# A change to a kernel

A Trainium2 kernel in raw Bass. Each change is traced through the code before it is run; then its result is given, and at the end why.

## The inputs

From the reference program:

~~~python
D_MODEL = 1024
BATCH = 1
SEQ = 512
DEPTH = 2
N_MIXERS = 2
N_RET_LAYERS = (DEPTH + 1) // 2
N_DSA_LAYERS = DEPTH // 2
D_FF = 2816
RMS_EPS = 1e-6
RET_HEADS = 4
RET_DK = D_MODEL // RET_HEADS
RET_DV = 2 * RET_DK
RET_CHUNK = 128
ROT_BASE = 10000.0
RET_IN = 2 * RET_HEADS * RET_DK + 2 * RET_HEADS * RET_DV
DSA_HEADS = 8
DSA_HEAD_DIM = D_MODEL // DSA_HEADS
DSA_Q_RANK = 256
DSA_KV_RANK = 256
IDX_HEADS = 8
IDX_DIM = 64
TOPK_MAX = 256
Q_BLOCK = 128
DSA_IN = DSA_Q_RANK + DSA_KV_RANK + IDX_DIM + IDX_HEADS
kernel_name = 'hybrid_retention_dsa_macaron'
_drawn_inputs = setup_inputs
def setup_inputs(seed: int = 0) -> dict:
    key = jax.random.key(seed)
    ks = iter(jax.random.split(key, 32))
    def w(shape, fan_in):
        return jax.random.normal(next(ks), shape, jnp.float32) * (fan_in ** -0.5)
    def gain(shape):
        return 1.0 + 0.02 * jax.random.normal(next(ks), shape, jnp.float32)
    NR, ND = N_RET_LAYERS, N_DSA_LAYERS
    return {
        'x': jax.random.normal(next(ks), (BATCH, SEQ, D_MODEL), jnp.float32),
        'norm_ffn1': gain((DEPTH, D_MODEL)),
        'w_ffn1_in': w((DEPTH, D_MODEL, 2 * D_FF), D_MODEL),
        'w_ffn1_out': w((DEPTH, D_FF, D_MODEL), D_FF),
        'norm_mix': gain((DEPTH, D_MODEL)),
        'norm_ffn2': gain((DEPTH, D_MODEL)),
        'w_ffn2_in': w((DEPTH, D_MODEL, 2 * D_FF), D_MODEL),
        'w_ffn2_out': w((DEPTH, D_FF, D_MODEL), D_FF),
        'ret_w_in': w((NR, D_MODEL, RET_IN), D_MODEL),
        'ret_w_out': w((NR, RET_HEADS * RET_DV, D_MODEL), RET_HEADS * RET_DV),
        'dsa_w_in': w((ND, D_MODEL, DSA_IN), D_MODEL),
        'dsa_q_norm': gain((ND, DSA_Q_RANK)),
        'dsa_kv_norm': gain((ND, DSA_KV_RANK)),
        'dsa_w_uq': w((ND, DSA_Q_RANK, DSA_HEADS * DSA_HEAD_DIM), DSA_Q_RANK),
        'dsa_w_qidx': w((ND, DSA_Q_RANK, IDX_HEADS * IDX_DIM), DSA_Q_RANK),
        'dsa_kidx_g': gain((ND, IDX_DIM)),
        'dsa_kidx_b': 0.02 * jax.random.normal(next(ks), (ND, IDX_DIM), jnp.float32),
        'dsa_w_uk': w((ND, DSA_KV_RANK, DSA_HEADS, DSA_HEAD_DIM), DSA_KV_RANK),
        'dsa_w_uv': w((ND, DSA_KV_RANK, DSA_HEADS, DSA_HEAD_DIM), DSA_KV_RANK),
        'dsa_w_out': w((ND, DSA_HEADS * DSA_HEAD_DIM, D_MODEL), DSA_HEADS * DSA_HEAD_DIM),
        'final_norm': gain((D_MODEL,)),
    }
def setup_inputs(seed=0):
    import zlib
    import numpy as np
    out = dict(_drawn_inputs(seed))
    spreads = {}
    factors = {'norm_ffn1': 3.043,
     'norm_ffn2': 4.071,
     'dsa_q_norm': 5.059,
     'dsa_kv_norm': 8.0,
     'dsa_kidx_g': 5.427,
     'dsa_kidx_b': 5.04,
     'final_norm': 2.95}
    for name, (base, spread) in spreads.items():
        noise = np.random.default_rng([zlib.crc32(name.encode()), seed]).standard_normal(out[name].shape)
        drawn = base * np.exp(spread * noise) if base else spread * noise
        out[name] = __import__('jax').numpy.asarray(drawn.astype(out[name].dtype))
    for name, factor in factors.items():
        out[name] = (out[name] * factor).astype(out[name].dtype)
    return out
~~~

## The kernel

This version passes the check below. Parts that the changes do not touch are left out, as marked.

~~~python
from contextlib import ExitStack
import numpy as np
import concourse.bass as bass
from concourse import mybir
P = 128
D_MODEL, SEQ, D_FF = 1024, 512, 2816
EPS = 1e-6
CHUNKS = D_MODEL // P
BLOCKS = SEQ // P
FF_TILES = D_FF // P
RET_HEADS, RET_DK, RET_DV = 4, 256, 512
ROT_BASE = 10000.0
RET_TILES = RET_HEADS * RET_DV // P
V_TILES = RET_DV // P
HEADS, HEAD_DIM = 8, 128
RANK = 256
IDX_HEADS, IDX_DIM = 8, 64
IDX_COLS = IDX_DIM + IDX_HEADS
TOP_K = min(256, SEQ // 4)
MASKED, TAKEN = -3.0e38, -3.4e38
UNSELECTED = -1.0e37
UNIT = 2048
HALF_TILES = FF_TILES // 2
OUT_UNIT = HALF_TILES * P
FFN_IN_UNITS, FFN_OUT_UNITS = FF_TILES, 2 * CHUNKS
FFN_UNITS = FFN_IN_UNITS + FFN_OUT_UNITS
RET_HEAD_UNITS = 6
RET_IN_UNITS, RET_OUT_UNITS = RET_HEADS * RET_HEAD_UNITS, CHUNKS
DSA_OUT_UNITS = 4
DSA_SIZES = [UNIT, CHUNKS * IDX_COLS, UNIT // 2, UNIT // 2, RANK // P * IDX_HEADS * IDX_DIM] \
    + [UNIT] * (3 + DSA_OUT_UNITS)
DSA_UNITS = len(DSA_SIZES)
assert DSA_UNITS % 2 == 0
SUBLAYERS = ("ffn", "ret", "ffn", "ffn", "dsa", "ffn")
UNITS_OF = {"ffn": FFN_UNITS, "ret": RET_IN_UNITS + RET_OUT_UNITS, "dsa": DSA_UNITS}
FIRST_UNIT = [sum(UNITS_OF[k] for k in SUBLAYERS[:s]) for s in range(len(SUBLAYERS) + 1)]
TILES_OF = {"ffn": FF_TILES, "ret": RET_TILES, "dsa": 0}
FIRST_TILE = [sum(TILES_OF[k] for k in SUBLAYERS[:s]) for s in range(len(SUBLAYERS) + 1)]
STATS = []
for _s, _kind in enumerate(SUBLAYERS):
    STATS.append(("norm", _s))
    if _kind == "ret":
        STATS += [("head", h) for h in range(RET_HEADS)]
STATS.append(("norm", len(SUBLAYERS)))
POOL_CHUNKS = CHUNKS // 2
FP32, FP32R = mybir.dt.float32, mybir.dt.float32r
ALU = mybir.AluOpType
ACT = mybir.ActivationFunctionType
def stat_count(which):
    return STATS.index(which) + 1
def broadcast_count(which):
    dsa = ("norm", SUBLAYERS.index("dsa"))
    return len([w for w in STATS[:stat_count(which)] if w != dsa])
def square_ops(which):
    if which == ("norm", 0):
        return 2 + 2 * POOL_CHUNKS
    return {"norm": 1 + 2 * CHUNKS, "head": V_TILES - 1}[which[0]]
def squares_before(which):
    return sum(square_ops(w) for w in STATS[:STATS.index(which)])
def hybrid_trunk_kernel(nc, x_in, w_ffn_in, w_ffn_out, w_ret_in, w_ret_out, w_dsa, w_dsa_idx,
                        gains_in, rotary_in, decay_in, out):
    with ExitStack() as ctx:
        build(nc, ctx, x_in, w_ffn_in, w_ffn_out, w_ret_in, w_ret_out, w_dsa, w_dsa_idx,
              gains_in, rotary_in, decay_in, out)
def build(nc, ctx, x_in, w_ffn_in, w_ffn_out, w_ret_in, w_ret_out, w_dsa, w_dsa_idx,
          gains_in, rotary_in, decay_in, out):
    top = (nc.sbuf_base + 63) // 64 * 64
    def place(name, width, dtype=FP32):
        nonlocal top
        t = nc.alloc_sbuf_tensor_at(name, [P, width], dtype, offset=top)
        top += (4 * width + 31) // 32 * 32
        return t
    x_res = place("x_res", CHUNKS * SEQ)
    xn_hi = place("xn_hi", CHUNKS * SEQ, FP32R)
    xn_lo = place("xn_lo", CHUNKS * SEQ, FP32R)
    w_raw = [place(f"w_raw{n}", UNIT) for n in range(2)]
    w_hi = [place(f"w_hi{n}", UNIT, FP32R) for n in range(2)]
    w_lo = [place(f"w_lo{n}", UNIT, FP32R) for n in range(2)]
    temp_at = top
    temp = place("temp", 4 * SEQ)
    r_norm = place("r_norm", SEQ)
    square = place("square", SEQ)
    square_sum = place("square_sum", SEQ)
    identity = place("identity", P)
    ones = place("ones", P)
    diagonal = place("diagonal", SEQ)
    GAINS = 7 * CHUNKS + 6
    gains = place("gains", GAINS)
    minus_half = place("minus_half", 16)
    mean_sq = place("mean_sq", BLOCKS)
    r_col = place("r_col", BLOCKS)
    head_r_col = place("head_r_col", BLOCKS)
    arena = top
    gated_hi = place("gated_hi", FF_TILES * SEQ, FP32R)
    gated_lo = place("gated_lo", FF_TILES * SEQ, FP32R)
    rot_cos = place("rot_cos", SEQ)
    rot_sin = place("rot_sin", SEQ)
    decay = place("decay", SEQ)
    after_tables = top
    top = arena
    ret_hi = place("ret_hi", RET_TILES * SEQ, FP32R)
    ret_lo = place("ret_lo", RET_TILES * SEQ, FP32R)
    q_rot = place("q_rot", 2 * SEQ)
    k_rot = place("k_rot", 2 * SEQ)
    v_tok = place("v_tok", BLOCKS * RET_DV)
    from_key = [sum(SEQ - P * i for i in range(j)) for j in range(BLOCKS + 1)]
    to_query = [sum(P * (i + 1) for i in range(b)) for b in range(BLOCKS + 1)]
    scores = place("scores", from_key[BLOCKS])
    r_head = place("r_head", SEQ)
    assert top <= arena + 8 * FF_TILES * SEQ
    top = arena
    q_heads = place("q_heads", HEADS * SEQ)
    o_hi = nc.alloc_sbuf_tensor_at("o_hi", [P, HEADS * SEQ], FP32R, offset=arena)
    k_heads = place("k_heads", HEADS * SEQ)
    v_at = top
    v_heads = place("v_heads", BLOCKS * D_MODEL)
    latents = nc.alloc_sbuf_tensor_at("latents", [P, 2 * BLOCKS * RANK], FP32, offset=v_at)
    o_lo = nc.alloc_sbuf_tensor_at("o_lo", [P, HEADS * SEQ], FP32R, offset=top)
    latent_hi = [place(f"latent_hi{n}", SEQ, FP32R) for n in range(4)]
    latent_lo = [place(f"latent_lo{n}", SEQ, FP32R) for n in range(4)]
    k_idx = place("k_idx", SEQ)
    q_idx = place("q_idx", IDX_HEADS * IDX_DIM // P * SEQ)
    idx_scores = place("idx_scores", to_query[BLOCKS])
    select_bias = place("select_bias", to_query[BLOCKS])
    probs_t = [place(f"probs_t{n}", SEQ) for n in range(3)]
    k_tok = place("k_tok", BLOCKS * IDX_DIM)
    k_twice = place("k_twice", BLOCKS * P)
    idx_w = place("idx_w", BLOCKS * IDX_HEADS)
    k_mean = place("k_mean", BLOCKS)
    sum_sq = place("sum_sq", 3 * BLOCKS)
    mean_sq3 = place("mean_sq3", 3 * BLOCKS)
    r_col3 = place("r_col3", 3 * BLOCKS)
    best8 = place("best8", 8)
    minus_max = place("minus_max", 4)
    row_sum = place("row_sum", 4)
    row_inv = place("row_inv", 4)
    bank = [ctx.enter_context(nc.psum_tensor(f"bank{n}", [P, SEQ], FP32)) for n in range(8)]
    def sem(name):
        return ctx.enter_context(nc.semaphore(name))
    x_loaded = [sem(f"x_loaded{n}") for n in range(CHUNKS // 2)]
    gains_loaded, rotary_loaded = sem("gains_loaded"), sem("rotary_loaded")
    gate0_loaded = sem("gate0_loaded")
    gate0_hi_made, gate0_lo_made = sem("gate0_hi_made"), sem("gate0_lo_made")
    x_squared, x_squares_added = sem("x_squared"), sem("x_squares_added")
    decay_loaded, decay_reloaded = sem("decay_loaded"), sem("decay_reloaded")
    raw_loaded = [sem(f"raw_loaded{n}") for n in range(2)]
    w_hi_made, w_lo_made = sem("w_hi_made"), sem("w_lo_made")
    unit_done = sem("unit_done")
    half_done = sem("half_done")
    x_updated = sem("x_updated")
    xn_hi_made, xn_lo_made = sem("xn_hi_made"), sem("xn_lo_made")
    squares_done = sem("squares_done")
    stat_done = sem("stat_done")
    mean_done = sem("mean_done")
    r_col_done = sem("r_col_done")
    diagonal_done = sem("diagonal_done")
    broadcast_done = sem("broadcast_done")
    r_ready = sem("r_ready")
    temp_filled = sem("temp_filled")
    silu_done = sem("silu_done")
    gated_done = sem("gated_done")
    gated_hi_made, gated_lo_made = sem("gated_hi_made"), sem("gated_lo_made")
    vector_step = sem("vector_step")
    rotary_scaled = sem("rotary_scaled")
    qk_done, qk_rotated = sem("qk_done"), sem("qk_rotated")
    v_scaled = sem("v_scaled")
    scores_done, scores_decayed = sem("scores_done"), sem("scores_decayed")
    ret_out_done = sem("ret_out_done")
    ret_squared = sem("ret_squared")
    consts_made = sem("consts_made")
    latents_copied, latents_squared, latents_scaled = (
        sem("latents_copied"), sem("latents_squared"), sem("latents_scaled"))
    idx_done = sem("idx_done")
    k_copied, k_centred, k_squared, k_scaled = (
        sem("k_copied"), sem("k_centred"), sem("k_squared"), sem("k_scaled"))
    mean3_done, r_col3_done = sem("mean3_done"), sem("r_col3_done")
    latents_turned, k_turned = sem("latents_turned"), sem("k_turned")
    latent_hi_made, latent_lo_made, k_idx_made = (
        sem("latent_hi_made"), sem("latent_lo_made"), sem("k_idx_made"))
    q_idx_done, q_idx_copied = sem("q_idx_done"), sem("q_idx_copied")
    dots_done, relu_done, weighted = sem("dots_done"), sem("relu_done"), sem("weighted")
    causal_done, bias_made = sem("causal_done"), sem("bias_made")
    proj_done, proj_copied = sem("proj_done"), sem("proj_copied")
    logits_done, max_done, exp_done, probs_done = (
        sem("logits_done"), sem("max_done"), sem("exp_done"), sem("probs_done"))
    probs_turned, probs_t_copied = sem("probs_turned"), sem("probs_t_copied")
    o_done, o_hi_made, o_lo_made = sem("o_done"), sem("o_hi_made"), sem("o_lo_made")
    y_done = sem("y_done")
    stored = sem("stored")
    block = ctx.enter_context(nc.Block())
    STAT_BANK = 7
    DSA_BLOCKS = range(TOP_K // P, BLOCKS)
    DOTS = [(b, hh) for b in DSA_BLOCKS for hh in range(IDX_HEADS)]
    DOT_BANKS = (4, 5, 6, 7)
    PROJ_BANKS = (0, 1, 4, 5)
    STEPS = [(b, h) for b in range(BLOCKS) for h in range(HEADS)]
    EARLY_ROUNDS, FIRST_ROUND_STEP = 2, 6
    Q_IDX_TILES = IDX_HEADS * IDX_DIM // P
    def cols(t, i, width=SEQ):
        return t[:, bass.ts(i, width)]
    def tile(t, i):
        return t[:, i * P:(i + 1) * P]
    def unit_size(u):
        for s, kind in enumerate(SUBLAYERS):
            n = u - FIRST_UNIT[s]
            if n < UNITS_OF[kind]:
                if kind == "ffn" and n >= FFN_IN_UNITS:
                    return OUT_UNIT
                return DSA_SIZES[n] if kind == "dsa" else UNIT
    def gain(norm, k):
        return gains[:, bass.ds(norm * CHUNKS + k, 1)]
    def squares_of(e):
        return cols((q_rot, k_rot)[e // 2], e % 2)
    def latent_bank(n):
        return bank[(5, 6, 2, 3)[n]]
    def scores_of(b):
        return idx_scores[:, to_query[b]:to_query[b + 1]]
    def step_bufs(i):
        keys = P * (STEPS[i][0] + 1)
        return (keys, bank[i % 3][:, :keys], cols(temp, i % 4)[:, :keys], bank[3 + i % 2][:, :keys],
                probs_t[i % 3][:, :keys], slice(i % 4, i % 4 + 1))
    def four_heads(t, q):
        part = t[:, :].rearrange("p (h t) -> p h t", h=HEADS)
        return part[:, 4 * (q % 2):4 * (q % 2) + 4, P * (q // 2):P * (q // 2 + 1)]
    def results_bank(q):
        return bank[5 + q % 3]
    @block.sync
    def _(sp):
        def load(u, source, pair=0):
            if u >= 2:
                sp.wait_ge(w_lo_made, u - 1 + 2 * pair)
            sp.dma_start(w_raw[u % 2][:, :source.shape[-1]], source).then_inc(raw_loaded[u % 2], 16)
        for s, kind in enumerate(SUBLAYERS):
            u0 = FIRST_UNIT[s]
            if kind == "ffn":
                f = SUBLAYERS[:s].count("ffn")
                first = 0
                if s == 0:
                    half = UNIT // 2
                    sp.dma_start(gains[:, :], gains_in).then_inc(gains_loaded, 16)
                    for k in range(0, CHUNKS, 2):
                        sp.dma_start(x_res[:, k * SEQ:(k + 2) * SEQ], x_in[:, k * SEQ:(k + 2) * SEQ])\
                            .then_inc(x_loaded[k // 2], 16)
                        if k == 0:
                            sp.dma_start(w_raw[0][:, :half], w_ffn_in[0][:, :half])\
                                .then_inc(gate0_loaded, 16)
                    sp.dma_start(w_raw[0][:, half:], w_ffn_in[0][:, half:]).then_inc(raw_loaded[0], 16)
                    load(1, w_ffn_in[1])
                    sp.dma_start(rot_cos[:, :], rotary_in[0]).then_inc(rotary_loaded, 16)
                    sp.dma_start(rot_sin[:, :], rotary_in[1]).then_inc(rotary_loaded, 16)
                    sp.dma_start(decay[:, :], decay_in[0]).then_inc(decay_loaded, 16)
                    first = 1
                with sp.Fori(0, FFN_IN_UNITS // 2 - first) as i:
                    for n in range(2):
                        load(u0 + 2 * first + n, w_ffn_in[2 * i + (f * FFN_IN_UNITS + 2 * first + n)], i)
                with sp.Fori(0, FFN_OUT_UNITS // 2) as i:
                    for n in range(2):
                        load(u0 + FFN_IN_UNITS + n, w_ffn_out[2 * i + (f * FFN_OUT_UNITS + n)], i)
            elif kind == "ret":
                with sp.Fori(0, RET_IN_UNITS // 2) as i:
                    for n in range(2):
                        load(u0 + n, w_ret_in[2 * i + n], i)
                with sp.Fori(0, RET_OUT_UNITS // 2) as i:
                    for n in range(2):
                        load(u0 + RET_IN_UNITS + n, w_ret_out[2 * i + n], i)
            else:
                half, idx = UNIT // 2, DSA_SIZES[1]
                sources = [w_dsa[0], w_dsa_idx[:, :idx], w_dsa[1][:, :half], w_dsa[1][:, half:],
                           w_dsa_idx[:, idx:]] + [w_dsa[n] for n in range(2, 5 + DSA_OUT_UNITS)]
                for n, source in enumerate(sources):
                    load(u0 + n, source)
        for k in range(CHUNKS):
            sp.wait_ge(y_done, k + 1)
            sp.dma_start(out[:, k, :], cols(x_res, k)).then_inc(stored, 16)
        sp.wait_ge(stored, 16 * CHUNKS)
    @block.gpsimd
    def _(pool):
        nc.gpsimd.memset(minus_half[:, :], -0.5).then_inc(consts_made, 1)
        nc.gpsimd.memset(ones[:, :], 1.0).then_inc(consts_made, 1)
        nc.gpsimd.memset(identity[:, :], 0.0).then_inc(consts_made, 1)
        pool.wait_ge(consts_made, 3)
        nc.gpsimd.affine_select(out=identity[:, :], in_=identity[:, :], compare_op=ALU.not_equal,
                                fill=1.0, base=0, pattern=[[-1, P]],
                                channel_multiplier=1).then_inc(consts_made, 1)
        def sum_norm_squares(s, chunk_ready):
            before = squares_before(("norm", s))
            nc.gpsimd.memset(square_sum[:, :], 0.0).then_inc(squares_done, 1)
            def chunk(k):
                chunk_ready(k)
                pool.wait_ge(squares_done, 2 * k + (before + 1))
                nc.gpsimd.tensor_tensor(square[:, :], cols(x_res, k), cols(x_res, k), ALU.mult)\
                    .then_inc(squares_done, 1)
                pool.wait_ge(squares_done, 2 * k + (before + 2))
                nc.gpsimd.tensor_tensor(square_sum[:, :], square_sum[:, :], square[:, :], ALU.add)\
                    .then_inc(squares_done, 1)
            if s == 0:
                for k in range(POOL_CHUNKS):
                    chunk(k)
                pool.wait_ge(x_squares_added, 2)
                pool.wait_ge(squares_done, before + 1 + 2 * POOL_CHUNKS)
                nc.gpsimd.tensor_tensor(square_sum[:, :], square_sum[:, :], cols(temp, 0), ALU.add)\
                    .then_inc(squares_done, 1)
            else:
                with pool.Fori(0, CHUNKS) as k:
                    chunk(k)
        def inverse_rms(which, to):
            pool.wait_ge(mean_done, stat_count(which))
            nc.gpsimd.tensor_tensor(to[:, :], mean_sq[:, :], minus_half[:, :BLOCKS], ALU.pow)\
                .then_inc(r_col_done, 1)
        sum_norm_squares(0, lambda k: pool.wait_ge(x_loaded[k // 2], 16))
        for s, kind in enumerate(SUBLAYERS):
            inverse_rms(("norm", s), r_col)
            if kind == "ret":
                for h in range(RET_HEADS):
                    before = squares_before(("head", h))
                    pool.wait_ge(ret_squared, V_TILES * h + 2)
                    nc.gpsimd.tensor_tensor(square_sum[:, :], squares_of(0), squares_of(1), ALU.add)\
                        .then_inc(squares_done, 1)
                    for e in range(2, V_TILES):
                        pool.wait_ge(ret_squared, V_TILES * h + e + 1)
                        pool.wait_ge(squares_done, before + e - 1)
                        nc.gpsimd.tensor_tensor(square_sum[:, :], square_sum[:, :], squares_of(e),
                                                ALU.add).then_inc(squares_done, 1)
                    if h + 1 < RET_HEADS:
                        pool.wait_ge(scores_decayed, BLOCKS * (h + 1))
                        pool.dma_start(decay[:, :], decay_in[h + 1]).then_inc(decay_reloaded, 16)
                    inverse_rms(("head", h), head_r_col)
            if kind == "dsa":
                for n, part in enumerate((slice(0, 2 * BLOCKS), slice(2 * BLOCKS, 3 * BLOCKS))):
                    pool.wait_ge(mean3_done, n + 2)
                    nc.gpsimd.tensor_tensor(r_col3[:, part], mean_sq3[:, part], minus_half[:, part],
                                            ALU.pow).then_inc(r_col3_done, 1)
                nc.gpsimd.memset(select_bias[:, :P], 0.0).then_inc(causal_done, 1)
                pool.wait_ge(causal_done, 1)
                nc.gpsimd.affine_select(out=select_bias[:, :P], in_=select_bias[:, :P],
                                        compare_op=ALU.is_ge, fill=UNSELECTED, base=0,
                                        pattern=[[-1, P]], channel_multiplier=1)\
                    .then_inc(causal_done, 1)
                for n, b in enumerate(DSA_BLOCKS):
                    pool.wait_ge(weighted, IDX_HEADS * (n + 1))
                    own = idx_scores[:, to_query[b + 1] - P:to_query[b + 1]]
                    nc.gpsimd.affine_select(out=own, in_=own, compare_op=ALU.is_ge, fill=MASKED,
                                            base=0, pattern=[[-1, P]], channel_multiplier=1)\
                        .then_inc(causal_done, 1)
            sum_norm_squares(s + 1, lambda k: pool.wait_ge(x_updated, k + (CHUNKS * s + 1)))
        inverse_rms(("norm", len(SUBLAYERS)), r_col)
    @block.scalar
    def _(act):
        copy = ACT.Copy
        def split_unit(u, pair=0):
            size = unit_size(u)
            act.wait_ge(raw_loaded[u % 2], 16 * (u // 2 + 1) + 16 * pair)
            if u >= 2:
                act.wait_ge(unit_done, u - 1 + 2 * pair)
            nc.scalar.activation(w_hi[u % 2][:, :size], w_raw[u % 2][:, :size], copy)\
                .then_inc(w_hi_made, 1)
        def stream_hi(norm, k):
            nc.scalar.activation(cols(xn_hi, k), cols(x_res, k), copy, scale=gain(norm, k))\
                .then_inc(xn_hi_made, 1)
        def copy_broadcast(which, to):
            act.wait_ge(broadcast_done, broadcast_count(which))
            nc.scalar.activation(to[:, :], bank[STAT_BANK][:, :], copy).then_inc(r_ready, 1)
        def gated_tile(count, slot, hi, index):
            gate = cols(temp, 2 * slot)
            act.wait_ge(temp_filled, count)
            nc.scalar.activation(gate, gate, ACT.Silu).then_inc(silu_done, 1)
            act.wait_ge(gated_done, count)
            nc.scalar.activation(cols(hi, index), gate, copy).then_inc(gated_hi_made, 1)
        def residual(s, d):
            act.wait_ge(x_updated, CHUNKS * s + 1 + d)
            stream_hi(s + 1, d)
        half = UNIT // 2
        act.wait_ge(gains_loaded, 16)
        for k in range(CHUNKS):
            if k % 2 == 0:
                act.wait_ge(x_loaded[k // 2], 16)
            stream_hi(0, k)
            if k == 0:
                act.wait_ge(gate0_loaded, 16)
                nc.scalar.activation(w_hi[0][:, :half], w_raw[0][:, :half], copy)\
                    .then_inc(gate0_hi_made, 1)
        act.wait_ge(raw_loaded[0], 16)
        nc.scalar.activation(w_hi[0][:, half:], w_raw[0][:, half:], copy).then_inc(w_hi_made, 1)
        for k in range(POOL_CHUNKS, CHUNKS):
            nc.scalar.activation(cols(temp, k - POOL_CHUNKS), cols(x_res, k), ACT.Square)\
                .then_inc(x_squared, 1)
        split_unit(1)
        for s, kind in enumerate(SUBLAYERS):
            u0, tile0 = FIRST_UNIT[s], FIRST_TILE[s]
            last = s == len(SUBLAYERS) - 1
            if kind == "ffn":
                def in_pair(first, pair):
                    for n in range(2):
                        step = 2 * first + n
                        split_unit(u0 + step + 2, pair)
                        if step == 0:
                            copy_broadcast(("norm", s), r_norm)
                        gated_tile(tile0 + step + 1 + 2 * pair, n, gated_hi, step + 2 * pair)
# ... lines 399 to 402 left out
                def out_tile(first, i):
                    for n in range(2):
                        if last and first == CHUNKS - 1:
                            continue
                        split_unit(u0 + FFN_IN_UNITS + 2 * first + n + 2, i)
                    if not last:
                        residual(s, first + i)
# ... lines 410 to 431 left out
                    def silu(e):
                        act.wait_ge(temp_filled, tile0 + V_TILES * h + e + 1)
                        nc.scalar.activation(cols(temp, e), cols(temp, e), ACT.Silu)\
                            .then_inc(silu_done, 1)
                    def result_hi(e):
                        n = V_TILES * h + e
                        act.wait_ge(gated_done, tile0 + n + 1)
                        nc.scalar.activation(cols(ret_hi, n), cols(temp, e), copy)\
                            .then_inc(gated_hi_made, 1)
# ... lines 441 to 459 left out
                def copy_latents(part):
                    for b in range(BLOCKS):
                        nc.scalar.activation(cols(latents, part * BLOCKS + b, RANK),
                                             bank[b][:, part * RANK:(part + 1) * RANK], copy,
                                             scale=r_col[:, b:b + 1]).then_inc(latents_copied, 1)
                def square_latents(part):
                    act.wait_ge(latents_copied, (part + 1) * BLOCKS)
                    for b in range(BLOCKS):
                        n, at = part * BLOCKS + b, 2 * part * BLOCKS + b
                        nc.scalar.activation(cols(temp, n, RANK), cols(latents, n, RANK), ACT.Square,
                                             accum_out=sum_sq[:, at:at + 1]).then_inc(latents_squared, 1)
                def latent_parts(part):
                    for n in (2 * part, 2 * part + 1):
                        act.wait_ge(latents_turned, n + 1)
                        nc.scalar.activation(latent_hi[n][:, :], latent_bank(n)[:, :], copy,
                                             scale=gains[:, 7 * CHUNKS + n:7 * CHUNKS + n + 1])\
                            .then_inc(latent_hi_made, 1)
# ... lines 477 to 526 left out
                def exps(i):
                    _, _, probs, _, _, at = step_bufs(i)
                    act.wait_ge(max_done, i + 1)
                    nc.scalar.activation(probs, probs, ACT.Exp, bias=minus_max[:, at], scale=-1.0,
                                         accum_out=row_sum[:, at]).then_inc(exp_done, 1)
                def copy_probs_t(i):
                    _, _, _, turned, to, _ = step_bufs(i)
                    act.wait_ge(probs_turned, i + 1)
                    if i >= 3:
                        act.wait_ge(o_done, i - 2)
                    nc.scalar.activation(to, turned, copy).then_inc(probs_t_copied, 1)
                def result_hi(q):
                    act.wait_ge(o_done, 4 * (q + 1))
                    nc.scalar.activation(four_heads(o_hi, q),
                                         results_bank(q)[:, :].rearrange("p (h t) -> p h t", h=4), copy)\
                        .then_inc(o_hi_made, 1)
# ... lines 543 to 557 left out
    def _(dve):
        steps = [0]
        def link(instruction):
            steps[0] += 1
            instruction.then_inc(vector_step, 1)
            dve.wait_ge(vector_step, steps[0])
        def split_unit(u, pair=0):
            size = unit_size(u)
            dve.wait_ge(w_hi_made, u + 1 + 2 * pair)
            nc.vector.tensor_tensor(w_lo[u % 2][:, :size], w_raw[u % 2][:, :size],
                                    w_hi[u % 2][:, :size].bitcast(FP32), ALU.subtract)\
                .then_inc(w_lo_made, 1)
        def stream_lo(norm, k):
            dve.wait_ge(xn_hi_made, CHUNKS * norm + 1 + k)
            nc.vector.scalar_tensor_tensor(cols(xn_lo, k), cols(x_res, k), gain(norm, k),
                                           cols(xn_hi, k).bitcast(FP32), ALU.mult, ALU.subtract)\
                .then_inc(xn_lo_made, 1)
        def mean_square(which, width):
            dve.wait_ge(stat_done, stat_count(which))
            nc.vector.tensor_scalar(mean_sq[:, :], bank[STAT_BANK][:, :BLOCKS], 1.0 / width, EPS,
                                    ALU.mult, ALU.add).then_inc(mean_done, 1)
        def spread(which, r):
            dve.wait_ge(r_col_done, stat_count(which))
            for b in range(BLOCKS):
                last = nc.vector.tensor_scalar(tile(diagonal, b), identity[:, :], r[:, b:b + 1], None,
                                               ALU.mult)
            last.then_inc(diagonal_done, 1)
        def fill_temp(slot, gate, value, factor):
            nc.vector.tensor_tensor(cols(temp, 2 * slot), gate[:, :], r_norm[:, :], ALU.mult)
            nc.vector.tensor_tensor(cols(temp, 2 * slot + 1), value[:, :], factor[:, :], ALU.mult)\
                .then_inc(temp_filled, 1)
        def gated_tile(count, slot, hi, lo, index):
            gate = cols(temp, 2 * slot)
            dve.wait_ge(silu_done, count)
            nc.vector.tensor_tensor(gate, gate, cols(temp, 2 * slot + 1), ALU.mult)\
                .then_inc(gated_done, 1)
            dve.wait_ge(gated_hi_made, count)
            nc.vector.tensor_tensor(cols(lo, index), gate, cols(hi, index).bitcast(FP32),
                                    ALU.subtract).then_inc(gated_lo_made, 1)
        def update(s, d, n, factor):
            nc.vector.scalar_tensor_tensor(cols(x_res, d), bank[4 + n][:, :], factor, cols(x_res, d),
                                           ALU.mult, ALU.add).then_inc(x_updated, 1)
# ... lines 600 to 619 left out
        for s, kind in enumerate(SUBLAYERS):
# ... lines 621 to 626 left out
                def in_pair(first, pair):
                    for n in range(2):
                        step = 2 * first + n
                        if step == 0:
                            dve.wait_ge(r_ready, broadcast_count(("norm", s)))
                        dve.wait_ge(unit_done, u0 + step + 1 + 2 * pair)
                        fill_temp(n, bank[2 * n], bank[2 * n + 1], r_norm)
                        split_unit(u0 + step + 2, pair)
                        gated_tile(tile0 + step + 1 + 2 * pair, n, gated_hi, gated_lo, step + 2 * pair)
# ... lines 636 to 639 left out
                def out_tile(d, n, pair):
                    u = u0 + FFN_IN_UNITS + 2 * d
                    at_end = last and d == CHUNKS - 1
                    if not at_end:
                        split_unit(u + 2, pair)
                    dve.wait_ge(unit_done, u + 2 + 2 * pair)
                    update(s, d + pair, n, 0.5)
                    if not at_end:
                        split_unit(u + 3, pair)
                    if not last:
                        stream_lo(s + 1, d + pair)
# ... lines 651 to 660 left out
                def rotate(to, even, odd):
                    for n, (a, b, op) in enumerate(((even, odd, ALU.subtract), (odd, even, ALU.add))):
                        nc.vector.tensor_tensor(cols(temp, 2 * n), a[:, :], rot_cos[:, :], ALU.mult)
                        link(nc.vector.tensor_tensor(cols(temp, 2 * n + 1), b[:, :], rot_sin[:, :],
                                                     ALU.mult))
                        done = nc.vector.tensor_tensor(cols(to, n), cols(temp, 2 * n),
                                                       cols(temp, 2 * n + 1), op)
                    done.then_inc(qk_rotated, 1)
# ... lines 669 to 686 left out
                    def scale_gate(e):
                        if e % 2 == 0:
                            dve.wait_ge(half_done, 2 * h + e // 2 + 1)
                        else:
                            dve.wait_ge(unit_done, u + 5 + e // 2)
                        nc.vector.tensor_tensor(cols(temp, e), bank[4 + e][:, :], r_norm[:, :], ALU.mult)\
                            .then_inc(temp_filled, 1)
                    def gate_result(e):
                        dve.wait_ge(silu_done, tile0 + V_TILES * h + e + 1)
                        steps[0] += 1
                        nc.vector.tensor_tensor(cols(temp, e), cols(temp, e), bank[e][:, :], ALU.mult)\
                            .then_inc(vector_step, 1)
                        return steps[0]
                    def norm_result(e, gated):
                        n = V_TILES * h + e
                        dve.wait_ge(vector_step, gated)
                        nc.vector.tensor_tensor(cols(temp, e), cols(temp, e), r_head[:, :], ALU.mult)\
                            .then_inc(gated_done, 1)
                        dve.wait_ge(gated_hi_made, tile0 + n + 1)
                        nc.vector.tensor_tensor(cols(ret_lo, n), cols(temp, e),
                                                cols(ret_hi, n).bitcast(FP32), ALU.subtract)\
                            .then_inc(gated_lo_made, 1)
# ... lines 709 to 724 left out
                def out_tile(d, n, pair):
                    u = u0 + RET_IN_UNITS + d
                    dve.wait_ge(unit_done, u + 1 + 2 * pair)
                    update(s, d + 2 * pair, n, 1.0)
                    split_unit(u + 2, pair)
                    stream_lo(s + 1, d + 2 * pair)
# ... lines 731 to 735 left out
            else:
                def mean_squares(part, width):
                    nc.vector.tensor_scalar(mean_sq3[:, part * BLOCKS:(part + 1) * BLOCKS],
                                            sum_sq[:, part * BLOCKS:(part + 1) * BLOCKS], 1.0 / width,
                                            EPS, ALU.mult, ALU.add).then_inc(mean3_done, 1)
                def scale_latents(part):
                    for b in range(BLOCKS):
                        at = 2 * part * BLOCKS + b
                        to = cols(latents, part * BLOCKS + b, RANK)
                        nc.vector.tensor_scalar(to, to, r_col3[:, at:at + 1], None, ALU.mult)\
                            .then_inc(latents_scaled, 1)
                def latent_parts(part):
                    for n in (2 * part, 2 * part + 1):
                        dve.wait_ge(latent_hi_made, n + 1)
                        nc.vector.scalar_tensor_tensor(latent_lo[n][:, :], latent_bank(n)[:, :],
                                                       gains[:, 7 * CHUNKS + n:7 * CHUNKS + n + 1],
                                                       latent_hi[n][:, :].bitcast(FP32), ALU.mult,
                                                       ALU.subtract).then_inc(latent_lo_made, 1)
                def choose_8(b):
                    link(nc.vector.max(best8[:, :], scores_of(b)))
                    link(nc.vector.match_replace(scores_of(b), best8[:, :], scores_of(b), TAKEN))
                def choice_to_bias(b):
                    nc.vector.tensor_scalar(select_bias[:, to_query[b]:to_query[b + 1]], scores_of(b),
                                            (MASKED + TAKEN) / 2, UNSELECTED, ALU.is_gt, ALU.mult)\
                        .then_inc(bias_made, 1)
# ... lines 761 to 812 left out
                for n, b in enumerate(DSA_BLOCKS):
                    dve.wait_ge(causal_done, n + 3)
                    for _ in range(EARLY_ROUNDS if b == last_block else TOP_K // 8):
                        choose_8(b)
                    if b != last_block:
                        choice_to_bias(b)
                        split_unit(u0 + 7 + n)
                def minimum(i):
                    b, _ = STEPS[i]
                    _, logits, probs, _, _, at = step_bufs(i)
                    if b in DSA_BLOCKS:
                        dve.wait_ge(bias_made, DSA_BLOCKS.index(b) + 1)
                    dve.wait_ge(logits_done, i + 1)
                    if i >= 4:
                        dve.wait_ge(probs_turned, i - 3)
                    nc.vector.tensor_tensor_reduce(
                        out=probs, in0=logits, in1=select_bias[:, to_query[b]:to_query[b + 1]],
                        scale=-HEAD_DIM ** -0.5, scalar=-UNSELECTED, op0=ALU.add, op1=ALU.min,
                        accum_out=minus_max[:, at]).then_inc(max_done, 1)
                def normalise(i):
                    _, _, probs, _, _, at = step_bufs(i)
                    dve.wait_ge(exp_done, i + 1)
                    link(nc.vector.reciprocal(row_inv[:, at], row_sum[:, at]))
                    nc.vector.tensor_scalar(probs, probs, row_inv[:, at], None, ALU.mult)\
                        .then_inc(probs_done, 1)
                def result_lo(q):
                    dve.wait_ge(o_hi_made, q + 1)
                    nc.vector.tensor_tensor(four_heads(o_lo, q),
                                            results_bank(q)[:, :].rearrange("p (h t) -> p h t", h=4),
                                            four_heads(o_hi, q).bitcast(FP32), ALU.subtract)\
                        .then_inc(o_lo_made, 1)
                minimum(0)
                minimum(1)
                for i in range(len(STEPS)):
                    normalise(i)
                    if i + 2 < len(STEPS):
                        minimum(i + 2)
                    rounds_done = EARLY_ROUNDS + i - FIRST_ROUND_STEP
                    if EARLY_ROUNDS <= rounds_done < TOP_K // 8:
                        choose_8(last_block)
                    elif rounds_done == TOP_K // 8:
# ... lines 854 to 879 left out
        def product(to, slot, at, hi, lo, start, stop):
            mm(to, w_hi[slot][:, at:at + P], hi, start=start, stop=False)
            mm(to, w_hi[slot][:, at:at + P], lo, start=False, stop=False)
            return mm(to, w_lo[slot][:, at:at + P], hi, start=False, stop=stop)
        def product_by_token(to, hi, lo, slot, at, width, start, stop):
            mm(to, hi, w_hi[slot][:, at:at + width], start=start, stop=False)
            mm(to, hi, w_lo[slot][:, at:at + width], start=False, stop=False)
            return mm(to, lo, w_hi[slot][:, at:at + width], start=False, stop=stop)
        def from_stream(to, slot, first_tile, ready=None):
            for k in range(CHUNKS):
                if ready is not None:
                    pe.wait_ge(xn_lo_made, ready + k + 1)
                done = product(to[:, :], slot, (first_tile + k) * P, cols(xn_hi, k), cols(xn_lo, k),
                               k == 0, k == CHUNKS - 1)
            return done
        def sum_over_features(which):
            pe.wait_ge(squares_done, squares_before(which) + square_ops(which))
            for b in range(BLOCKS):
                done = mm(bank[STAT_BANK][:, b:b + 1], tile(square_sum, b), ones[:, :1], start=True,
                          stop=True)
            done.then_inc(stat_done, 1)
        def broadcast(which):
            pe.wait_ge(diagonal_done, broadcast_count(which))
            mm(bank[STAT_BANK][:, :], ones[:, :], diagonal[:, :], start=True, stop=True)\
                .then_inc(broadcast_done, 1)
# ... lines 905 to 932 left out
                def out_tile(d, n, pair):
                    if d >= 2:
                        pe.wait_ge(x_updated, CHUNKS * s + d - 1 + pair)
                    for half in range(2):
                        pe.wait_ge(w_lo_made, u0 + FFN_IN_UNITS + 2 * d + half + 1 + 2 * pair)
                        for kk in range(HALF_TILES):
                            k = HALF_TILES * half + kk
                            if d == 0:
                                pe.wait_ge(gated_lo_made, tile0 + k + 1)
                            done = product(bank[4 + n][:, :], half, kk * P, cols(gated_hi, k),
                                           cols(gated_lo, k), k == 0, k == FF_TILES - 1)
                        done.then_inc(unit_done, 1)
# ... lines 945 to 1005 left out
                def out_tile(d, n, pair):
                    if d >= 2:
                        pe.wait_ge(x_updated, CHUNKS * s + d - 1 + pair)
                    pe.wait_ge(w_lo_made, u0 + RET_IN_UNITS + d + 1 + pair)
                    for k in range(RET_TILES):
                        if d == 0:
                            pe.wait_ge(gated_lo_made, tile0 + k + 1)
                        done = product(bank[4 + n][:, :], n, k * P, cols(ret_hi, k), cols(ret_lo, k),
                                       k == 0, k == RET_TILES - 1)
                    done.then_inc(unit_done, 1)
# ... lines 1016 to 1021 left out
                def latent_products(slot, part, k, at):
                    for b in range(BLOCKS):
                        done = product_by_token(
                            bank[b][:, part * RANK:(part + 1) * RANK], tile(xn_hi, k * BLOCKS + b),
                            tile(xn_lo, k * BLOCKS + b), slot, at, RANK, k == 0, k == CHUNKS - 1)
                    return done
                def turn_latents(part):
                    pe.wait_ge(latents_scaled, (part + 1) * BLOCKS)
                    for n in range(2):
                        for b in range(BLOCKS):
                            done = nc.tensor.transpose(tile(latent_bank(2 * part + n), b),
                                                       tile(latents, (part * BLOCKS + b) * 2 + n),
                                                       identity[:, :])
                        done.then_inc(latents_turned, 1)
# ... lines 1036 to 1105 left out
                def logits(i):
                    b, h = STEPS[i]
                    if i >= 3:
                        pe.wait_ge(max_done, i - 2)
                    mm(step_bufs(i)[1], tile(q_heads, h * BLOCKS + b),
                       k_heads[:, h * SEQ:h * SEQ + P * (b + 1)], start=True, stop=True)\
                        .then_inc(logits_done, 1)
                def turn_probs(i):
                    b, _ = STEPS[i]
                    _, _, probs, turned, _, _ = step_bufs(i)
                    pe.wait_ge(probs_done, i + 1)
                    if i >= 2:
                        pe.wait_ge(probs_t_copied, i - 1)
                    for j in range(b + 1):
                        done = nc.tensor.transpose(tile(turned, j), tile(probs, j), identity[:, :])
                    done.then_inc(probs_turned, 1)
                def results(i):
                    b, h = STEPS[i]
                    pe.wait_ge(probs_t_copied, i + 1)
                    if i % 4 == 0 and i >= 12:
                        pe.wait_ge(o_lo_made, i // 4 - 2)
                    for j in range(b + 1):
                        done = mm(tile(results_bank(i // 4), h % 4), tile(v_heads, j * HEADS + h),
                                  tile(step_bufs(i)[4], j), start=j == 0, stop=j == b)
                    done.then_inc(o_done, 1)
# ... lines 1131 to 1154 left out
def rotary_table():
    pairs = RET_DK // 2
    freq = np.float32(1.0) / np.float32(ROT_BASE) ** np.linspace(0.0, 1.0, pairs, dtype=np.float32)
    angle = (np.arange(SEQ, dtype=np.float32)[None, :] * freq.astype(np.float32)[:, None]).astype(np.float32)
    return np.stack([np.cos(angle), np.sin(angle)]).astype(np.float32)
def decay_table():
    log_gamma = np.log(1.0 - 2.0 ** (-5.0 - np.arange(RET_HEADS)))
    ahead = np.arange(SEQ)[None, :] - np.arange(P)[:, None]
    table = np.exp(np.maximum(ahead, 0)[None] * log_gamma[:, None, None]) * (ahead >= 0)[None]
    return (table * RET_DK ** -0.5).astype(np.float32)
def stationary(w):
    rows, columns = w.shape
    return w.reshape(rows // P, P, columns // P, P).transpose(2, 1, 0, 3)
def laid_out(a):
# ... lines 1169 to 1206 left out
    norms += [by_partition(np.tile(f32[n][0], 2)) for n in ("dsa_kidx_g", "dsa_kidx_b")]
# ... lines 1208 to 1220 left out
def kernel(**inputs):
    import concourse.bacc as bacc
    from concourse.bass_utils import run_bass_kernel_spmd
    nc = bacc.Bacc("TRN2", target_bir_lowering=False, num_devices=1)
    arrays = {k: np.ascontiguousarray(v) for k, v in laid_out(inputs).items()}
    args = {k: nc.dram_tensor(k, v.shape, mybir.dt.from_np(v.dtype), kind="ExternalInput").ap()
            for k, v in arrays.items()}
    out = nc.dram_tensor("out", (P, CHUNKS, SEQ), FP32, kind="ExternalOutput").ap()
    hybrid_trunk_kernel(nc, *args.values(), out)
    result = run_bass_kernel_spmd(nc, [arrays], core_ids=[0]).results[0]["out"]
    return np.ascontiguousarray(result.transpose(2, 1, 0).reshape(1, SEQ, D_MODEL))
~~~

## The check

Each version is built for the chip and then run in the instruction-level simulator with its race detector on. The run must end, and the outputs must be finite and agree with the reference within bounds. A version can fail by a data race, a semaphore race, a deadlock, NaN or inf, wrong values, a read of memory that it has not written, or a refusal by the build. The simulator fills memory that was never written with NaN and refuses most reads of bytes that still belong to an earlier tile.

## Change 1, to the kernel above

~~~diff
--- before.py
+++ after.py
@@ -194,7 +194,7 @@
     DOT_BANKS = (4, 5, 6, 7)
     PROJ_BANKS = (0, 1, 4, 5)
     STEPS = [(b, h) for b in range(BLOCKS) for h in range(HEADS)]
-    EARLY_ROUNDS, FIRST_ROUND_STEP = 2, 6
+    EARLY_ROUNDS, FIRST_ROUND_STEP = 4, 6
     Q_IDX_TILES = IDX_HEADS * IDX_DIM // P
     def cols(t, i, width=SEQ):
         return t[:, bass.ts(i, width)]
~~~

### Trace

1. The diff has one hunk: `EARLY_ROUNDS, FIRST_ROUND_STEP = 2, 6` becomes `4, 6`. Printed uses are on the Vector queue: the early `range(EARLY_ROUNDS if b == last_block else TOP_K // 8)` and the step loop's `rounds_done = EARLY_ROUNDS + i - FIRST_ROUND_STEP` with its two tests. Buffers touched through them are `idx_scores`, `best8` and `select_bias`; the semaphores are `vector_step` and `bias_made`.

2. Constants. `TOP_K = min(256, 512 // 4)` = 128, so `TOP_K // 8` = 16 and `DSA_BLOCKS = range(1, 4)`, that is 1, 2, 3. The definition of `last_block` is not printed; its name and the steps below fit 3. `STEPS` has 32 entries, and block 3 owns steps 24 to 31.

3. Does the number of rounds still total 16? Before: 2 early, then `2 <= i - 4 < 16`, so i = 6 to 19, 14 rounds, total 16. After: 4 early, then `4 <= i - 2 < 16`. At i = 5 `rounds_done` is 3, no round; at i = 6 it is 4, a round; at i = 12 it is 10, a round; at i = 17 it is 15, the last round. That is 12, total 16. The same 128 scores become `TAKEN`, so the selected set is the same.

4. The finishing branch `elif rounds_done == TOP_K // 8` now fires at i = 18 instead of 20. It fires exactly once, since `rounds_done` grows by one per step. Its body is left out; it presumably makes the last bias.

5. Is the bias made before it is needed? `minimum(24)` is issued in iteration i = 22 and waits `bias_made` for `DSA_BLOCKS.index(3) + 1` = 3. Iteration 18 precedes 22 on the same queue, so a bias produced there comes earlier than before. `minimum(8)` and `minimum(16)` wait for 1 and 2, which the early loop supplies through `choice_to_bias(b)` for blocks 1 and 2. Those counts are unchanged.

6. Do the two extra early rounds read scores that are not ready? For block 3, n = 2, and `dve.wait_ge(causal_done, n + 3)` waits for 5: two increments from the diagonal bias, then one per masked block. Pool reaches the fifth only after `weighted` reaches 24 and its own `affine_select` on block 3. This wait stands ahead of every early round, whether two or four, so rounds 3 and 4 see finished scores.

7. Are the added rounds ordered against their Vector neighbours? The Trainium skill warns that a same-engine read after write needs a semaphore despite the drain. `choose_8` wraps both `max` and `match_replace` in `link`, which increments `vector_step` and waits for the new count. Thus `best8` is complete before `match_replace`, and the replaced scores are complete before the next `max` or the bias comparison.

8. Does `vector_step` drift? `steps[0]` is advanced at each emitted instruction in a Python loop, so moved rounds take consecutive numbers. Each round is two links; the total stays 32 for the block. In `normalise(i)` the link for `row_inv` takes whatever number comes next, and only Vector increments in the printed lines.

9. Can more early work form a wait cycle? The rounds wait only on Vector's own `vector_step`, so two more before `minimum(0)` delay but add no foreign dependency. Steps 18 and 19 lose a round each, again without a foreign wait.

10. Could the earlier finishing branch block? If its hidden body also splits a weight unit (units 7 and 8 use `split_unit(u0 + 7 + n)`), it would wait `w_hi_made` from Scalar. By i = 18, `minimum(20)` and the normalise of step 18 have been issued, so Scalar can advance through `exps(20)`. Where Scalar splits that unit is left out and cannot be settled; it remains the one residual doubt.

11. Shapes and memory: `best8` is eight wide, `scores_of(3)` covers columns 768 to 1280, and no operand, slot or bank is altered. The scores share no printed bytes with `temp` or `probs_t`, which are placed separately.

12. Weighing: the riskiest moved access is the third early round's read of block 3's scores, closed by `dve.wait_ge(causal_done, n + 3)` and the links. The range starts where the early rounds end, because both use the same constant. The forecast is a pass, with the unseen branch body as remaining risk.

Verdict before the run: it passes the check (chance of passing: 94 in 100).

### Result

The version passed the check.

## Why change 1 passed

A near version deadlocked:

~~~text
DeadlockException: Deadlock detected!
simulate(): machine quiescent with 7 timeline(s) still parked — deadlock:
  Core 0: DVE waits for an instruction of its own.
  The program has branches, so an instruction said to be still to come may never run.
  Core 0: DVE is stuck at I-3406 (EventSemaphore, just before kernel.py:828): bias_made (Sem165) is 2 and must be >= 3. DVE I-3458 (TensorScalarPtr, kernel.py:758) would add 1, but comes 36 instructions after this wait, on the same engine.
[cut]
~~~

From that version to this one:

~~~diff
--- before.py
+++ after.py
@@ -195,5 +195,5 @@
     PROJ_BANKS = (0, 1, 4, 5)
     STEPS = [(b, h) for b in range(BLOCKS) for h in range(HEADS)]
-    EARLY_ROUNDS, FIRST_ROUND_STEP = 2, 12
+    EARLY_ROUNDS, FIRST_ROUND_STEP = 4, 6
     Q_IDX_TILES = IDX_HEADS * IDX_DIM // P
     def cols(t, i, width=SEQ):
~~~

The tightest place is the bias for block 3. Iteration i issues `minimum(i + 2)` before its selection round, so `minimum(24)`, the first step of block 3, comes in iteration 22. It waits `dve.wait_ge(bias_made, DSA_BLOCKS.index(b) + 1)`, here 3. The third increment comes from the same Vector queue, so it must be issued in iteration 21 or earlier. That rule follows from the code.

With `4, 6`, `rounds_done` is i - 2. It reaches `TOP_K // 8` = 16 at i = 18, four iterations ahead of the wait. The 4 early and 12 later rounds, i = 6 to 17, still total 16. `dve.wait_ge(causal_done, n + 3)` stands before all early rounds, and `link` orders each round after the last.

The near version had `2, 12`: `rounds_done` is i - 10 and reaches 16 only at i = 26, after the wait in iteration 22. The message shows this: `bias_made` is 2 and must be 3, and I-3458, which would add 1, comes 36 instructions later on the same engine. The changed line holds exactly the two constants that place that increment. The passing parent, `2, 6`, finished at i = 20.

On a chip. No chip run of this version is shown, and a pass in the simulator leaves that open.

The trace in hindsight. The forecast was right. Step 5 decided it: `minimum(24)` is issued at i = 22, and the bias is made at i = 18, ahead of it. Step 3 supplies the matching total, 4 + 12 = 16. Step 4 guessed that the hidden branch makes the last bias; the near version's message likely confirms it, since I-3458 is the missing `bias_made` increment. Step 10 rested on left-out lines about a weight split, and the pass settles that nothing there deadlocks in the simulator. Step 12 named the third early round's read as riskiest, though the near run shows that the wait in step 5 is where these constants can break the kernel.

To carry over. When rounds of work are moved among the steps of an in-order queue, compute the step at which the last round's increment is issued and check that it precedes the same queue's wait for it. Also recount that the early and later rounds still make up the full total.
